# A change to a kernel

A Trainium2 kernel in raw Bass. Each change is traced through the code before it is run; then its result is given, and at the end why.

## The inputs

From the reference program:

~~~python
D_MODEL = 1024
BATCH = 1
SEQ = 512
DEPTH = 1
CHUNK = 64
D_MIX = D_MODEL
N_GROUPS = 4
GROUP_W = D_MIX // N_GROUPS
HEAD_DIM = 64
FOX_HEADS = GROUP_W // HEAD_DIM
FOX_DH = HEAD_DIM
Q_BLOCK = 128
FOX_BIAS_INIT = 2.0
GDN_HEADS = GROUP_W // HEAD_DIM
GDN_DK = HEAD_DIM
GDN_DV = HEAD_DIM
GDN_CONV = 4
HG_HEADS = GROUP_W // HEAD_DIM
HG_DK = HEAD_DIM
HG_DV = HEAD_DIM
HG_KW = HG_HEADS * HG_DK
GLA_HEADS = GROUP_W // HEAD_DIM
GLA_DV = HEAD_DIM
GLA_DK = HEAD_DIM // 2
GLA_KW = GLA_HEADS * GLA_DK
GLA_RANK = 16
GLA_NORM = 16.0
LA_BLOCK = 16
D_FF = ((8 * D_MODEL // 3 + 255) // 256) * 256
FFN_CONV = 3
EPS = 1e-6
IN_SIZES = (
    3 * GROUP_W, FOX_HEADS,
    3 * GROUP_W, GDN_HEADS, GDN_HEADS, GROUP_W,
    HG_KW, HG_KW, GROUP_W, GROUP_W,
    2 * GLA_KW, GROUP_W, GLA_RANK, GROUP_W,
)
IN_COLS = sum(IN_SIZES)
DEPTH_2 = 2
N_CONV_LAYERS = DEPTH_2 // 2
N_MLA_LAYERS = DEPTH_2 - N_CONV_LAYERS
CONV_WIDTH = 3
V_HEAD_DIM = 128
N_HEADS = D_MODEL // V_HEAD_DIM
def setup_inputs(seed=0):
    out = dict(first_inputs(seed))
    for name, value in second_inputs(seed + 1).items():
        if name != "x":
            out[name + "_2"] = value
    return out
def setup_inputs(seed=0):
    import zlib
    import numpy as np
    out = dict(_drawn_inputs(seed))
    spreads = {}
    factors = {'fox_b_f': 17.342,
     'gla_b_gk': 4.251,
     'ffn_conv_b': 3.886,
     'conv_norm_g_2': 4.487,
     'conv_ffn_norm_g_2': 27.13,
     'kv_norm_g_2': 40.593,
     'kv_latent_norm_g_2': 47.072,
     'mla_norm_g_2': 41.852,
     'mla_q_norm_g_2': 41.572,
     'mla_ffn_norm_g_2': 39.276,
     'final_norm_g_2': 7.994}
    for name, (base, spread) in spreads.items():
        noise = np.random.default_rng([zlib.crc32(name.encode()), seed]).standard_normal(out[name].shape)
        drawn = base * np.exp(spread * noise) if base else spread * noise
        out[name] = jnp.asarray(drawn.astype(out[name].dtype))
    for name, factor in factors.items():
        out[name] = (out[name] * factor).astype(out[name].dtype)
    return out
~~~

## The kernel

This version passes the check below. Parts that the changes do not touch are left out, as marked.

~~~python
import numpy as np
import concourse.bass as bass
from concourse import mybir
from contextlib import ExitStack
F32 = mybir.dt.float32
F32R = mybir.dt.float32r
I32 = mybir.dt.int32
ALU = mybir.AluOpType
ACT = mybir.ActivationFunctionType
AX = mybir.AxisListType
P = 128
T = 512
# ... lines 13 to 92 left out
FIRST = {}
# ... lines 94 to 104 left out
        add("w_in", "w_in", KT, [(0, c, P)])
    for i in range(8):
        add("w_in", "w_in", KT, [(0, hg + P * i, P)])
    for i in (2, 3, 0, 1, 4, 5):
        add("w_in", "w_in", KT, [(0, P * i, P)])
    for i in range(KT):
        add("w_out", "w_out", KT, [(0, P * i, P)])
    def ffn(stage, up, down):
        for i in range(FT):
            add(stage + "_up", up, KT, [(0, P * i, P)])
            add(stage + "_up", up, KT, [(0, FF + P * i, P)])
        for i in range(KT):
            for k0, k in THIRDS:
                add(stage + "_down", down, k, [(k0 * P, P * i, P)])
    ffn("ffn1", "w_up", "w_down")
    for i in range(KT):
        for part in range(3):
            add("conv_in", "conv_w_in_2", KT, [(0, part * D + P * i, P)])
    for i in range(KT):
        add("conv_out", "conv_w_out_2", KT, [(0, P * i, P)])
    ffn("ffn2", "conv_ffn_w13_2", "conv_ffn_w2_2")
    for c in [0, P, P + 64]:
        add("dkv", "w_dkv_2", KT, [(0, c, P)])
    for i in range(3):
        add("dq", "mla_w_dq_2", KT, [(0, P * i, P)])
    for part in range(2):
        for g in range(2):
            add("ukv", "w_ukv_2", 2, [(0, (4 * g + h) * 256 + part * P, P) for h in range(4)])
    for g in range(2):
        add("uq", "mla_w_uq_2", 3, [(0, 192 * (4 * g + h) + P, 64) for h in range(4)])
        for p in range(2):
            add("uq", "mla_w_uq_2", 3, [(0, 192 * (4 * g + 2 * p + h), P) for h in range(2)])
    for i in range(KT):
        add("w_o", "mla_w_o_2", KT, [(0, P * i, P)])
    ffn("ffn3", "mla_ffn_w13_2", "mla_ffn_w2_2")
_units()
LOADED = []
_sum = [0] * RAW
for _u, (_n, _k, _c, _pieces) in enumerate(UNITS):
    _sum[_u % RAW] += 16 * len(_pieces)
    LOADED.append(_sum[_u % RAW])
class Steps:
    def __init__(self, sems, known):
        self.sems, self.known = sems, known
        self.count = dict.fromkeys(sems, 0)
        self.at, self.banks, self.ring, self.last = {}, {}, 0, {}
    def step(self, engine, name):
        assert name not in self.at, name
        self.count[engine] += 1
        self.at[name] = (engine, self.count[engine])
        return self.sems[engine], 1
    def after(self, name):
        if self.known is None:
            return self.sems["dve"], 1
        engine, value = self.known.at[name]
        return self.sems[engine], value
    def take_bank(self, key, n):
        b = self.ring % n
        self.ring += 1
        self.banks[key] = b
        before = self.last.get(b)
        self.last[b] = key
        return b, before
    def bank(self, key):
        return self.known.banks[key] if self.known else 0
TILE0, NORM0, PAIR0, GATED0, XPART0 = {}, {}, {}, {}, {}
_tiles = _pairs = _gates = 0
for _s in ["w_out", "ffn1_up", "ffn1_down", "conv_in", "conv_out", "ffn2_up", "ffn2_down", "w_o", "ffn3_up", "ffn3_down"]:
    TILE0[_s] = _tiles
    if _s == "conv_in" or _s.endswith("_up"):
        _n = KT if _s == "conv_in" else FT
        PAIR0[_s], GATED0[_s] = _pairs, _gates
        _tiles += (3 if _s == "conv_in" else 2) * _n
        _pairs += _n
        _gates += 0 if _s == "conv_in" else _n
    else:
        NORM0[_s] = KT * len(NORM0)
        _tiles += KT
for _s in ["norm2_g", "conv_norm_g_2", "conv_ffn_norm_g_2", "kv_norm_g_2", "mla_norm_g_2", "mla_ffn_norm_g_2",
           "final_norm_g_2"]:
# ... lines 185 to 191 stand in the diff
X_SUMS = ("t1", "t2", "t3", "t4")
XREAD0 = {_s: (KT - 1) * _n for _n, _s in enumerate(["norm2_g", "mla_norm_g_2", "mla_ffn_norm_g_2"])}
def build(nc, A, cst_d, out_d, known):
    ctx = ExitStack()
    with ctx:
        def sb(name, shape, dt=F32, c=ctx):
            return c.enter_context(nc.sbuf_tensor(name, shape, dt))
        def sem(name):
            return ctx.enter_context(nc.semaphore(name))
        xT = sb("xT", [P, KT, T])
        xhi = sb("xhi", [P, KT, T], F32R)
        xlo = sb("xlo", [P, KT, T], F32R)
        raw = sb("raw", [P, RAW, UNIT])
        whi = sb("whi", [P, PARTS, UNIT], F32R)
        wlo = sb("wlo", [P, PARTS, UNIT], F32R)
        cst = sb("cst", [P, NCONST])
        pcol = sb("pcol", [P, NPCOL])
        gbias = sb("gbias", [P, 4])
        sq = sb("sq", [P, 2, T])
        ssq = sb("ssq", [P, T])
        rs = sb("rs", [P, T])
        xg = sb("xg", [P, 2, T])
        stat = sb("stat", [P, 4, 4])
        credit = sb("credit", [P, 112])
        ps = ctx.enter_context(nc.psum_tensor("ps", [P, 8, T], F32))
        NRING = 6
        def acc(tile):
            return ps[:, tile % 2, :]
        def ring(b):
            return ps[:, 2 + b, :]
        def C(name):
            at, n = _COLS[name]
            return cst[:, at:at + n]
        def par(name, k=0):
            return pcol[:, _ROWS[name][0] + k:_ROWS[name][0] + k + 1]
        def tile_of(buf, m):
            return buf[:, bass.ds(m, 1), :].rearrange("p o t -> p (o t)")
        S = Steps({e: sem(f"{e}_steps") for e in ("pe", "act", "dve", "pool")}, known)
        step, after = S.step, S.after
        unit_loaded = [sem(f"unit_loaded{i}") for i in range(RAW)]
        hi_split, lo_split, unit_used = sem("hi_split"), sem("lo_split"), sem("unit_used")
        acc_free = sem("acc_free")
        x_hi, x_lo, squared, summed = sem("x_hi"), sem("x_lo"), sem("squared"), sem("summed")
        tap_done, tap2_done, conv_done, gated = sem("tap_done"), sem("tap2_done"), sem("conv_done"), sem("gated")
        prod_done, prod_hi, prod_lo = sem("prod_done"), sem("prod_hi"), sem("prod_lo")
        x_read = sem("x_read")
        sums_made, sums_hi, sums_lo = sem("sums_made"), sem("sums_hi"), sem("sums_lo")
        block_done, block_kept, block_added = sem("block_done"), sem("block_kept"), sem("block_added")
        S.sems["acc_free"] = acc_free
        x_loaded = [sem(f"x_loaded{i}") for i in range(TT)]
        cst0_loaded, cst_loaded = sem("cst0_loaded"), sem("cst_loaded")
        rows_loaded, small_loaded, x_again = sem("rows_loaded"), sem("small_loaded"), sem("x_again")
        pos_loaded, stored = sem("pos_loaded"), sem("stored")
        v, a, g, t_ = nc.vector, nc.scalar, nc.gpsimd, nc.tensor
        def f32(ap):
            return ap.bitcast(F32)
        def pe_ring(pe, key):
            b, before = S.take_bank(key, NRING)
            if before is not None:
                pe.wait_ge(*after(f"{before} taken"))
            return ring(b)
        def full(eng, key):
            eng.wait_ge(*after(f"{key} full"))
            return ring(S.bank(key))
        def unit_view(buf, u):
            _, kt, n, _ = UNITS[u]
            return buf[:, u % (RAW if buf is raw else PARTS), 0:kt * n].rearrange("p (k c) -> p k c", c=n)
        def is_past(u, i, per):
            return u + (per * i if isinstance(i, int) else 0) >= len(UNITS)
        def in_loop(value, i, per):
            return value if i is None else value + per * i
        def load_unit(sp, u):
            name, kt, n, pieces = UNITS[u]
            if u >= RAW:
                sp.wait_ge(lo_split, u - RAW + 1)
            at = 0
            for r0, c0, m in pieces:
                dst = unit_view(raw, u)[:, :, at:at + m]
                src = A[name][r0:r0 + kt * P, c0:c0 + m].rearrange("(k p) c -> p k c", p=P)
                sp.dma_start(dst, src).then_inc(unit_loaded[u % RAW], 16)
# ... lines 272 to 284 left out
        def split_hi(act, u, i=None, per=0):
# ... lines 286 to 289 left out
            if u >= PARTS:
                act.wait_ge(unit_used, in_loop(u - PARTS + 1, i, per))
# ... lines 292 to 303 left out
        def product(pe, u, tile, i=None, per=0, x=(xhi, xlo), k0=0, start=True, stop=True, ready=None, cols=0,
# ... lines 305 to 315 left out
            if ks is None or ks[1] == kt:
                last.then_inc(*(step("pe", full) if full else (unit_used, 1)))
        def pe_sum(pe, name, n0):
            out = pe_ring(pe, f"{name} sum")
            pe.wait_ge(summed, n0 + KT + 2)
# ... lines 321 to 329 left out
        def dve_scale(dve, name, tiles, src, gain, hi, lo, rstd, r, before=None, unit=None):
# ... lines 331 to 360 left out
        def act_regain(act, name, k, used):
            if k < KT - 1:
                act.wait_ge(x_read, XREAD0[name] + k + 1)
            else:
                act.wait_ge(unit_used, used)
# ... lines 366 to 380 left out
        def pe_residual(pe, stage, thirds, x, ready, order=None):
            per, np_, tiles = round_of(thirds)
            parts = THIRDS if thirds else ((0, KT),)
            n0 = TILE0[stage]
            regained = x[0] is xhi
            def body(i, last, begin=0):
                for j in range(begin, per):
                    m, part = divmod(j, np_)
                    reads = last and j == per - 1
                    if part == 0:
                        pe.wait_ge(acc_free, n0 + m + 1 + tiles * i)
                    product(pe, FIRST[stage] + j, m, i, per, x, parts[part][0], part == 0, part == np_ - 1,
                            ready if m == 0 else None, order=None if reads else order, reads=reads)
            if x[0] is c_hi:
                for m, ks in ((0, (0, KT - 1)), (1, (0, KT // 2)), (0, (KT - 1, KT)), (1, (KT // 2, KT))):
                    if ks[0] == 0:
                        pe.wait_ge(acc_free, n0 + m + 1)
# ... lines 398 to 403 left out
        def act_residual(act, stage, thirds, gain, following=None):
            per, np_, tiles = round_of(thirds)
            r0, n0 = NORM0[stage], TILE0[stage]
            def square(i, m):
                act.wait_ge(acc_free, n0 + m + 3 + tiles * i)
                act.wait_ge(summed, r0 + m + 1 + tiles * i)
                a.activation(sq[:, m % 2, :], tile_of(xT, m + tiles * i), ACT.Square).then_inc(squared, 1)
            def body(i, begun):
                for j in range(per):
# ... lines 413 to 418 left out
                    if begun and j == per - 1:
                        act.wait_ge(acc_free, n0 + m + 3 + tiles * i)
# ... lines 421 to 428 left out
        def dve_residual(dve, stage, thirds, gain, following=None):
            per, np_, tiles = round_of(thirds)
            n0 = TILE0[stage]
            def body(i, begun):
                for j in range(per):
                    if begun and j == per - 1:
                        dve_regain(dve, begun, range(5))
                    if j % np_ == np_ - 1:
                        m = j // np_
                        dve.wait_ge(unit_used, FIRST[stage] + j + 1 + per * i)
                        x = tile_of(xT, m + tiles * i)
                        v.tensor_tensor(x, acc(m), x, ALU.add).then_inc(acc_free, 1)
# ... lines 441 to 445 left out
                    if j % np_ == np_ - 1 and gain:
                        dve.wait_ge(acc_free, n0 + m + 3 + tiles * i)
# ... lines 448 to 473 left out
        def pe_up(pe, stage, name, gain, residual):
            n0 = TILE0[stage]
            def body(i, first):
                for j in range(4):
                    pe.wait_ge(acc_free, n0 + j + 1 + 4 * i)
# ... lines 479 to 484 left out
        def act_up(act, stage, conv, h_hi, zS, yg, yu):
            u0, p0, n0 = FIRST[stage], PAIR0[stage], TILE0[stage]
            a.preload_act_table_set("silu_and_others")
            with act.Fori(0, FT // 2) as i:
                for j in range(4):
# ... lines 490 to 492 left out
                    if conv:
                        mt = m + FT * is_up
                        act.wait_ge(prod_done, p0 + pair + 1 + 2 * i)
                        act.wait_ge(acc_free, n0 + j + 3 + 4 * i)
# ... lines 497 to 500 left out
                            a.activation(yg[:, pair, :], yg[:, pair, :], ACT.Silu).then_inc(gated, 1)
                    elif not is_up:
                        act.wait_ge(acc_free, n0 + j + 3 + 4 * i)
                        a.activation(yg[:, pair, :], zS[:, 0, :], ACT.Silu).then_inc(gated, 1)
                    if is_up:
                        act.wait_ge(prod_done, p0 + pair + 3 + 2 * i)
                        a.activation(tile_of(h_hi, m), xg[:, pair, :], ACT.Copy).then_inc(prod_hi, 1)
        def dve_up(dve, stage, conv, rstd, zS, yg, yu):
            u0, p0, n0 = FIRST[stage], PAIR0[stage], TILE0[stage]
            dve.wait_ge(*after(rstd))
            with dve.Fori(0, FT // 2) as i:
                for j in range(4):
                    pair, is_up = j // 2, j % 2
                    z = zS[:, is_up, :]
                    dve.wait_ge(unit_used, u0 + j + 1 + 4 * i)
                    if conv:
                        dve.wait_ge(conv_done, j + 1 + 4 * i)
                    else:
                        dve.wait_ge(prod_done, p0 + pair + 2 + 2 * i)
                    v.tensor_tensor(z, acc(j), rs[:, :], ALU.mult).then_inc(acc_free, 1)
                    split_lo(dve, u0 + j + 2, i, 4)
                    dve.wait_ge(acc_free, n0 + j + 3 + 4 * i)
                    if conv:
                        y, mt = (yu if is_up else yg)[:, pair, :], pair + 2 * i + FT * is_up
                        dve.wait_ge(tap_done, j + 1 + 4 * i)
                        v.scalar_tensor_tensor(y[:, 1:T], z[:, 0:T - 1], ffn_w(1, mt), y[:, 1:T], ALU.mult,
                                               ALU.add).then_inc(tap2_done, 1)
                        dve.wait_ge(tap2_done, j + 1 + 4 * i)
                        v.scalar_tensor_tensor(y[:, 2:T], z[:, 0:T - 2], ffn_w(0, mt), y[:, 2:T], ALU.mult,
                                               ALU.add).then_inc(conv_done, 1)
                    if is_up:
                        if conv:
                            dve.wait_ge(conv_done, j + 3 + 4 * i)
                        dve.wait_ge(gated, GATED0[stage] + pair + 1 + 2 * i)
                        dve.wait_ge(prod_lo, p0 + pair + 1 + 2 * i)
                        v.tensor_tensor(xg[:, pair, :], yg[:, pair, :], yu[:, pair, :] if conv else z,
                                        ALU.mult).then_inc(prod_done, 1)
        def nth(stage, i, s, each):
            return each * (SEVENS * SEVEN0[stage] + s + (0 if i is None else PATTERN.count(True) * i))
        def in_pairs(value, i):
            return in_loop(value, i, len(PATTERN))
        def in_units(value, i):
            return in_loop(value, i, 2 * len(PATTERN))
        def w_part(buf, more, u, name):
            g0, u0 = buf[:, u % PARTS, :], buf[:, (u + 1) % PARTS, :]
            return {"g0": g0[:, 0:HU], "g1": g0[:, HU:UNIT], "s3": u0[:, 0:HU], "u1": u0[:, HU:UNIT],
                    "s1": more[:, 0, :], "s2": more[:, 1, :], "s4": more[:, 2, :]}[name]
        def x_part(name):
            if name in X_SUMS:
                n = X_SUMS.index(name)
                return [b[:, n, :, :] for b in (t_hi, t_lo)]
            k0, c0 = {"x11": (0, 0), "x21": (4, 0), "x22": (4, HT)}[name]
            return [b[:, k0:k0 + 4, c0:c0 + HT] for b in (xhi, xlo)]
        def seven_bank(stage, n):
            b, at = {"m1": (0, 0), "m6": (1, 0), "m2": (1, HT), "m5": (2, 0), "m3": (3, 0), "m7": (4, 0), "m4": (5, 0)}[n]
            return ring(S.bank(f"{stage} bank{b}"))[:, at:at + HT]
        def pair_bank(stage, odd, j):
            return ring(S.bank(f"{stage} bank{j}")) if odd else acc(j)
        def pe_pair(pe, stage, u, i, odd, ready=None, also=None):
            n0 = TILE0[stage]
            for j in range(2):
                if i is not None or u:
                    pe.wait_ge(acc_free, in_units(n0 + u, i))
                else:
                    pe.wait_ge(acc_free, n0 + j + 1)
                product(pe, FIRST[stage] + u + j, j, i, 2 * len(PATTERN), ready=None if j else ready,
                        out=pair_bank(stage, odd, j))
                if also and j == 0:
                    also()
        def pe_seven(pe, stage, u, i, s):
            n0, b0 = TILE0[stage] + u, nth(stage, i, s, 4)
            u += FIRST[stage]
            def multiply(n, w, x):
                (xh, xl), wh, wl = x_part(x), w_part(whi, w_hi, u, w), w_part(wlo, w_lo, u, w)
                for k in range(4):
                    cols = slice(k * P, (k + 1) * P)
                    last = passes(seven_bank(stage, n), wh[:, cols], wl[:, cols], xh[:, k, :], xl[:, k, :],
                                  k == 0, k == 3)
                return last
            pe.wait_ge(acc_free, in_units(n0 + 1, i))
            pe.wait_ge(sums_lo, nth(stage, i, s, 2) + 2)
            multiply("m1", "g0", "x11").then_inc(block_done, 1)
            multiply("m6", "s2", "t2")
            multiply("m5", "s1", "t1").then_inc(block_done, 1)
            multiply("m2", "g1", "x21").then_inc(unit_used, 1)
            pe.wait_ge(lo_split, in_units(u + 1, i))
            multiply("m3", "s4", "x22").then_inc(block_done, 1)
            pe.wait_ge(lo_split, in_units(u + 2, i))
            pe.wait_ge(acc_free, in_units(n0 + 2, i))
            multiply("m7", "s3", "t3").then_inc(block_done, 1)
            multiply("m4", "u1", "t4").then_inc(unit_used, 1)
        def pe_up_seven(pe, stage, name, gain, residual):
            n0 = TILE0[stage]
            pe_pair(pe, stage, 0, None, False, parts_of(gain), lambda: pe_sum(pe, name, NORM0[residual]))
            for n in range(NRING):
                pe_ring(pe, f"{stage} bank{n}")
                S.at[f"{stage} bank{n} taken"] = ("acc_free", n0 + 2 * FT + 2)
            pe_pair(pe, stage, 2, None, True)
            for n in X_SUMS:
                pe.wait_ge(*after(f"{stage} {n} lo"))
            with pe.Fori(0, ROUNDS) as i:
                for n, special in enumerate(PATTERN):
                    if special:
                        pe_seven(pe, stage, 4 + 2 * n, i, sum(PATTERN[:n]))
                    else:
                        pe_pair(pe, stage, 4 + 2 * n, i, False)
            for odd in range(2):
                pe_pair(pe, stage, LAST_PAIRS + 2 * odd, None, odd)
        def act_x_sums(act, stage, gain):
            act.wait_ge(unit_used, FIRST[stage])
            act.wait_ge(acc_free, TILE0[stage] + 2)
            for k in range(4):
                last = a.activation(tf["t3"][:, k, :], xT[:, k, HT:T], ACT.Copy, scale=par(gain, k))
            last.then_inc(*step("act", f"{stage} x12"))
            act.wait_ge(*after(f"{stage} d1"))
            for k in range(4):
                last = a.activation(tf["t1"][:, k, :], tf["t1"][:, k, :], ACT.Copy, scale=par(gain, k))
            last.then_inc(*step("act", f"{stage} t1"))
        def act_x_sums_hi(act, stage, names):
            for n in names:
                act.wait_ge(*after(f"{stage} {n}"))
                a.activation(t_hi[:, X_SUMS.index(n), :, :], tf[n], ACT.Copy).then_inc(*step("act", f"{stage} {n} hi"))
        def dve_x_difference(dve, stage):
            dve.wait_ge(unit_used, FIRST[stage])
            dve.wait_ge(acc_free, TILE0[stage] + 2)
            v.tensor_tensor(tf["t1"], xT[:, 0:4, HT:T], xT[:, 0:4, 0:HT],
                            ALU.subtract).then_inc(*step("dve", f"{stage} d1"))
        def dve_x_sum(dve, stage, gain, name):
            c0, less, ready = {"t3": (HT, "t3", "x12"), "t2": (HT, "t1", "t1"), "t4": (0, "t2", "t2")}[name]
            dve.wait_ge(*after(f"{stage} {ready}"))
            for k in range(4):
                last = v.scalar_tensor_tensor(tf[name][:, k, :], xT[:, 4 + k, c0:c0 + HT], par(gain, 4 + k),
                                              tf[less][:, k, :], ALU.mult, ALU.subtract)
            last.then_inc(*step("dve", f"{stage} {name}"))
        def dve_x_sum_lo(dve, stage, n):
            dve.wait_ge(*after(f"{stage} {n} hi"))
            at = X_SUMS.index(n)
            v.tensor_tensor(t_lo[:, at, :, :], tf[n], f32(t_hi[:, at, :, :]),
                            ALU.subtract).then_inc(*step("dve", f"{stage} {n} lo"))
        def act_silu_gate(act, stage, u, i, zS, yg):
            act.wait_ge(acc_free, in_units(TILE0[stage] + u + 3, i))
            a.activation(yg[:, u // 2 % 2, :], zS[:, 0, :], ACT.Silu).then_inc(gated, 1)
        def act_two_sums_hi(act, stage, i, s):
            act.wait_ge(sums_made, nth(stage, i, s, 4) + 2)
            a.activation(w_hi[:, 0:2, :], xg[:, :, :], ACT.Copy).then_inc(sums_hi, 1)
        def act_last_sum_hi(act, stage, u, i, s):
            act.wait_ge(sums_made, nth(stage, i, s, 4) + 4)
            a.activation(w_hi[:, 2, :], raw[:, (FIRST[stage] + u) % RAW, HU:UNIT], ACT.Copy).then_inc(sums_hi, 1)
        def act_pair(act, stage, n, i, zS, yg):
            special, following = PATTERN[n], PATTERN[(n + 1) % len(PATTERN)]
            u, s, per = 4 + 2 * n, sum(PATTERN[:n]), 2 * len(PATTERN)
            b0 = nth(stage, i, s, 4)
            if special:
                act.wait_ge(sums_made, b0 + 3)
            split_hi(act, FIRST[stage] + u + 1, i, per)
            if special:
                act.wait_ge(block_done, b0 + 1)
                act.wait_ge(acc_free, in_units(TILE0[stage] + u + 1, i))
                a.activation(kept["m1"], seven_bank(stage, "m1"), ACT.Copy).then_inc(block_kept, 1)
                if following:
                    act.wait_ge(block_done, b0 + 2)
            if following:
                act_two_sums_hi(act, stage, i, s + special)
            split_hi(act, FIRST[stage] + u + 2, i, per)
            if special and following:
                act.wait_ge(block_done, b0 + 3)
                act_last_sum_hi(act, stage, u + 2, i, s + special)
            act_silu_gate(act, stage, u, i, zS, yg)
            if following and not special:
                act_last_sum_hi(act, stage, u + 2, i, s + special)
        def act_begin_seven(act, stage, name, gain):
            a.preload_act_table_set("natural_log_exp_and_others")
            act_x_sums(act, stage, gain)
            split_hi(act, FIRST[stage] + 2)
            act_rstd(act, name, D, rs[:, :], table=False)
        def act_up_seven(act, stage, h, h_hi, zS, yg):
            u0 = FIRST[stage]
            a.preload_act_table_set("silu_and_others")
            act_silu_gate(act, stage, 0, None, zS, yg)
            act_x_sums_hi(act, stage, ("t1",))
            split_hi(act, u0 + 3)
            act_x_sums_hi(act, stage, ("t3", "t2"))
            split_hi(act, u0 + 4)
            act_silu_gate(act, stage, 2, None, zS, yg)
            act_x_sums_hi(act, stage, ("t4",))
            with act.Fori(0, ROUNDS) as i:
                for n in range(len(PATTERN)):
                    act_pair(act, stage, n, i, zS, yg)
            u = LAST_PAIRS
            split_hi(act, u0 + u + 1)
            for j, tiles in enumerate((range(0, 6), range(6, 12), range(12, 17), range(17, 21))):
                for m in tiles:
                    act_product_hi(act, stage, m, h, h_hi)
                split_hi(act, u0 + u + j + 2)
                if j % 2 == 0:
                    act_silu_gate(act, stage, u + j, None, zS, yg)
            act_product_hi(act, stage, FT - 1, h, h_hi)
        def act_product_hi(act, stage, m, h, h_hi):
            act.wait_ge(prod_done, PAIR0[stage] + m + 3)
            a.activation(h_hi[:, m, :], h[:, m, :], ACT.Copy).then_inc(prod_hi, 1)
        def pool_products_late(pool, stage, h, h_hi, h_lo):
            for m in range(FT):
                pool.wait_ge(prod_hi, PAIR0[stage] + m + 1)
                g.tensor_tensor(h_lo[:, m, :], h[:, m, :], f32(h_hi[:, m, :]), ALU.subtract).then_inc(prod_lo, 1)
        def dve_w_sums(dve, stage, u, i, s):
            u += FIRST[stage]
            per, s0 = 2 * len(PATTERN), nth(stage, i, s, 4)
            gate, up = raw[:, u % RAW, :], raw[:, (u + 1) % RAW, :]
            for n in range(2):
                dve.wait_ge(unit_loaded[(u + n) % RAW], in_loop(LOADED[u + n], i, 16 * per // RAW))
            v.tensor_tensor(xg[:, 0, :], up[:, 0:HU], up[:, HU:UNIT], ALU.add).then_inc(sums_made, 1)
            dve.wait_ge(sums_made, s0 + 1)
            v.tensor_tensor(xg[:, 1, :], xg[:, 0, :], gate[:, 0:HU], ALU.subtract).then_inc(sums_made, 1)
            v.tensor_tensor(up[:, 0:HU], gate[:, 0:HU], up[:, 0:HU], ALU.subtract).then_inc(sums_made, 1)
        def dve_two_sums_lo(dve, stage, i, s):
            dve.wait_ge(sums_hi, nth(stage, i, s, 2) + 1)
            v.tensor_tensor(w_lo[:, 0:2, :], xg[:, :, :], f32(w_hi[:, 0:2, :]), ALU.subtract).then_inc(sums_lo, 1)
        def dve_gate_lo(dve, stage, u, i, s):
            u += FIRST[stage]
            part = raw[:, u % RAW, HU:UNIT]
            dve.wait_ge(hi_split, in_units(u + 1, i))
            v.tensor_tensor(wlo[:, u % PARTS, :], raw[:, u % RAW, :], f32(whi[:, u % PARTS, :]),
                            ALU.subtract).then_inc(sums_lo, 1)
            dve.wait_ge(sums_lo, nth(stage, i, s, 2) + 2)
            v.tensor_tensor(part, part, xg[:, 1, :], ALU.subtract).then_inc(sums_made, 1)
        def dve_last_sum_lo(dve, stage, u, i, s):
            dve.wait_ge(sums_hi, nth(stage, i, s, 2) + 2)
            v.tensor_tensor(w_lo[:, 2, :], raw[:, (FIRST[stage] + u) % RAW, HU:UNIT], f32(w_hi[:, 2, :]),
                            ALU.subtract).then_inc(lo_split, 1)
        def dve_up_unit(dve, stage, u, i, j, odd, zS):
            dve.wait_ge(unit_used, in_units(FIRST[stage] + u + j + 1, i))
            dve.wait_ge(prod_done, in_pairs(PAIR0[stage] + u // 2 + 2, i))
            v.tensor_tensor(zS[:, j, :], pair_bank(stage, odd, j), rs[:, :], ALU.mult).then_inc(acc_free, 1)
        def dve_product(dve, stage, u, i, h, zS, yg):
            dve.wait_ge(acc_free, in_units(TILE0[stage] + u + 4, i))
            dve.wait_ge(gated, in_pairs(GATED0[stage] + u // 2 + 1, i))
            v.tensor_tensor(tile_of(h, in_pairs(u // 2, i)), yg[:, u // 2 % 2, :], zS[:, 1, :],
                            ALU.mult).then_inc(prod_done, 1)
        def dve_pair(dve, stage, n, i, h, zS, yg):
            special, following = PATTERN[n], PATTERN[(n + 1) % len(PATTERN)]
            u, s, per = 4 + 2 * n, sum(PATTERN[:n]), 2 * len(PATTERN)
            u0, b0, a0 = FIRST[stage] + u, nth(stage, i, s, 4), nth(stage, i, s, 7)
            split_lo(dve, u0 + 1, i, per)
            if following:
                dve_w_sums(dve, stage, u + 2, i, s + special)
            if special:
                dve.wait_ge(block_kept, nth(stage, i, s, 1) + 1)
                dve.wait_ge(unit_used, in_units(u0 + 1, i))
                v.tensor_tensor(kept["u2"], seven_bank(stage, "m6"), kept["m1"], ALU.add).then_inc(block_added, 1)
                v.tensor_tensor(zS[:, 0, 0:HT], seven_bank(stage, "m2"), kept["m1"], ALU.add).then_inc(block_added, 1)
                dve.wait_ge(block_added, a0 + 1)
                v.tensor_tensor(kept["u4"], seven_bank(stage, "m5"), kept["u2"], ALU.add).then_inc(block_added, 1)
            if following:
                dve_two_sums_lo(dve, stage, i, s + special)
            if not special:
                dve_up_unit(dve, stage, u, i, 0, 0, zS)
            if following:
                dve_gate_lo(dve, stage, u + 2, i, s + special)
            else:
                split_lo(dve, u0 + 2, i, per)
            if special:
                dve.wait_ge(block_done, b0 + 3)
                dve.wait_ge(block_added, a0 + 3)
                v.tensor_tensor(zS[:, 0, HT:T], seven_bank(stage, "m3"), kept["u4"], ALU.add).then_inc(block_added, 1)
                dve.wait_ge(block_added, a0 + 4)
                v.tensor_tensor(zS[:, 0, :], zS[:, 0, :], rs[:, :], ALU.mult).then_inc(acc_free, 1)
            if following:
                dve_last_sum_lo(dve, stage, u + 2, i, s + special)
            if special:
                dve.wait_ge(block_done, b0 + 4)
                v.tensor_tensor(kept["u3"], seven_bank(stage, "m7"), kept["u2"], ALU.add).then_inc(block_added, 1)
                dve.wait_ge(block_added, a0 + 5)
                v.tensor_tensor(zS[:, 1, HT:T], seven_bank(stage, "m5"), kept["u3"], ALU.add).then_inc(block_added, 1)
                dve.wait_ge(unit_used, in_units(u0 + 2, i))
                v.tensor_tensor(zS[:, 1, 0:HT], seven_bank(stage, "m4"), kept["u3"], ALU.add).then_inc(block_added, 1)
                dve.wait_ge(block_added, a0 + 7)
                v.tensor_tensor(zS[:, 1, :], zS[:, 1, :], rs[:, :], ALU.mult).then_inc(acc_free, 1)
            else:
                dve_up_unit(dve, stage, u, i, 1, 0, zS)
            dve_product(dve, stage, u, i, h, zS, yg)
        def dve_up_seven(dve, stage, gain, rstd, h, zS, yg):
            u0 = FIRST[stage]
            dve_x_difference(dve, stage)
            dve_x_sum(dve, stage, gain, "t3")
            dve_x_sum(dve, stage, gain, "t2")
            split_lo(dve, u0 + 2)
            dve.wait_ge(*after(rstd))
            dve_up_unit(dve, stage, 0, None, 0, 0, zS)
            dve_x_sum(dve, stage, gain, "t4")
            dve_up_unit(dve, stage, 0, None, 1, 0, zS)
            split_lo(dve, u0 + 3)
            dve_product(dve, stage, 0, None, h, zS, yg)
            dve_x_sum_lo(dve, stage, "t1")
            dve_x_sum_lo(dve, stage, "t3")
            dve_up_unit(dve, stage, 2, None, 0, 1, zS)
            split_lo(dve, u0 + 4)
            dve_x_sum_lo(dve, stage, "t2")
            dve_up_unit(dve, stage, 2, None, 1, 1, zS)
            dve_product(dve, stage, 2, None, h, zS, yg)
            dve_x_sum_lo(dve, stage, "t4")
            with dve.Fori(0, ROUNDS) as i:
                for n in range(len(PATTERN)):
                    dve_pair(dve, stage, n, i, h, zS, yg)
            u = LAST_PAIRS
            split_lo(dve, u0 + u + 1)
            for n in range(4):
                odd, j = divmod(n, 2)
                dve_up_unit(dve, stage, u + 2 * odd, None, j, odd, zS)
                split_lo(dve, u0 + u + n + 2)
                if j:
                    dve_product(dve, stage, u + 2 * odd, None, h, zS, yg)
        def pool_products(pool, stage, n, h_hi, h_lo):
            p0 = PAIR0[stage]
            with pool.Fori(0, n // 2) as i:
                for m in range(2):
                    pool.wait_ge(prod_hi, p0 + m + 1 + 2 * i)
                    g.tensor_tensor(tile_of(h_lo, m + 2 * i), xg[:, m, :], f32(tile_of(h_hi, m + 2 * i)),
                                    ALU.subtract).then_inc(prod_lo, 1)
        def pe_conv_in(pe):
            n0 = TILE0["conv_in"]
            def body(i, first):
                for j in range(12):
                    pe.wait_ge(acc_free, n0 + j + 1 + 12 * i)
                    product(pe, FIRST["conv_in"] + j, j, i, 12,
                            ready=parts_of("conv_norm_g_2") if first and j == 0 else None)
                    if first and j == 0:
                        pe_sum(pe, "conv norm", NORM0["ffn1_down"])
            body(0, True)
            with pe.Fori(1, KT // 4) as i:
                body(i, False)
        def act_conv_in(act, h_hi, zS, yS):
            u0, p0 = FIRST["conv_in"], PAIR0["conv_in"]
            with act.Fori(0, KT // 4) as i:
                for j in range(12):
                    m, part = divmod(j, 3)
                    split_hi(act, u0 + j + 2, i, 12)
                    if part == 2:
                        act.wait_ge(acc_free, TILE0["conv_in"] + j + 3 + 12 * i)
# ... lines 839 to 843 left out
        def dve_conv_in(dve, bS, cS, zS, yS, r2):
            u0, p0, n0 = FIRST["conv_in"], PAIR0["conv_in"], TILE0["conv_in"]
# ... lines 846 to 848 left out
            with dve.Fori(0, KT // 4) as i:
                for j in range(12):
                    m, part = divmod(j, 3)
                    z, y = zS[:, m % 2, :], yS[:, m % 2, :]
                    dve.wait_ge(unit_used, u0 + j + 1 + 12 * i)
                    if part == 0:
                        dve.wait_ge(prod_done, p0 + m + 1 + 4 * i)
                    if part < 2:
                        v.tensor_tensor((bS, cS)[part][:, m % 2, :], acc(j), (rs, r2)[part][:, :],
                                        ALU.mult).then_inc(acc_free, 1)
                        split_lo(dve, u0 + j + 2, i, 12)
                        continue
                    dve.wait_ge(acc_free, n0 + j + 2 + 12 * i)
                    v.tensor_tensor(z, cS[:, m % 2, :], acc(j), ALU.mult).then_inc(acc_free, 1)
# ... lines 863 to 866 left out
                    dve.wait_ge(acc_free, n0 + j + 3 + 12 * i)
# ... lines 868 to 908 left out
        def pool_init(pool):
            for n, s in enumerate((acc_free, summed, prod_done, prod_lo, conv_done)):
# ... lines 911 to 1005 left out
        def act_copy_in(act, u, dst, scale=1.0):
            act.wait_ge(unit_used, u + 1)
# ... lines 1008 to 1066 left out
        def dve_gate_in(dve):
            dve.wait_ge(small_loaded, 16 * N_SMALL)
            dve.wait_ge(unit_used, 7)
# ... lines 1070 to 1117 left out
        def act_gdn_tap(act, i):
            act.wait_ge(unit_used, i + 1)
# ... lines 1120 to 1711 left out
        def act_hg_unit(act, n):
# ... lines 1713 to 1720 left out
            act.wait_ge(unit_used, u + 1)
# ... lines 1722 to 1982 left out
        def pe_mla(pe):
# ... lines 1984 to 2007 left out
            for gr in range(2):
                pe.wait_ge(lo_split, u + 2 + gr + 1)
                wh, wl = (unit_view(b, u + 2 + gr) for b in (whi, wlo))
                for t in range(TT):
# ... lines 2012 to 2016 left out
                    last.then_inc(*(step("pe", f"v{gr}{t} full") if t < TT - 1 else (unit_used, 1)))
# ... lines 2018 to 2051 left out
        def act_mla(act):
# ... lines 2053 to 2071 left out
            for h in range(NH2):
                act.wait_ge(*after(f"kn{h} full") if h % 4 < 3 else (unit_used, u + h // 4 + 1))
# ... lines 2074 to 2080 left out
            for gr in range(2):
                for t in range(TT):
                    act.wait_ge(*after(f"v{gr}{t} full") if t < TT - 1 else (unit_used, u + 2 + gr + 1))
# ... lines 2084 to 2092 left out
            for gr in range(2):
                for p in range(2):
                    i = 2 * gr + p
                    act.wait_ge(*after(f"qp{i} full") if p == 0 else (unit_used, u + 3 * gr + 1))
# ... lines 2097 to 2099 left out
                for p in range(2):
                    for hh in range(2):
                        h = 4 * gr + 2 * p + hh
                        act.wait_ge(*after(f"qn{h} full") if hh == 0 else (unit_used, u + 3 * gr + p + 2))
# ... lines 2104 to 2147 left out
        def dve_mla(dve):
            dve.wait_ge(*after("mla norm rstd"))
            u = FIRST["dkv"]
            for i in range(3):
                if i == 2:
                    dve_regain(dve, "mla_norm_g_2", range(5))
                dve.wait_ge(unit_used, u + i + 1)
# ... lines 2155 to 2161 left out
            for i in range(3):
                dve.wait_ge(unit_used, u + i + 1)
# ... lines 2164 to 2202 left out
        def pe_final(pe):
            for half, t in HALVES:
# ... lines 2205 to 2211 left out
                if half and t >= 2:
                    out = acc(t)
                    pe.wait_ge(acc_free, TILE0["ffn3_down"] + KT + t - 1)
# ... lines 2215 to 2455 left out
        def _(dve):
# ... lines 2457 to 2488 left out
            def in_chunks(c):
                if c == 0:
                    split_lo(dve, 16)
                    dve_silu(dve, "gla g1", mixT[:, 7, :])
# ... lines 2493 to 2569 left out
    arrays.update(params=params, constants=constants())
# ... lines 2571 to 2581 left out
~~~

## The check

Each version is built for the chip and then run in the instruction-level simulator with its race detector on. The run must end, and the outputs must be finite and agree with the reference within bounds. A version can fail by a data race, a semaphore race, a deadlock, NaN or inf, wrong values, a read of memory that it has not written, or a refusal by the build. The simulator fills memory that was never written with NaN and refuses most reads of bytes that still belong to an earlier tile.

## Change 1, to the kernel above

~~~diff
--- before.py
+++ after.py
@@ -185,7 +185,7 @@
     XPART0[_s] = KT * len(XPART0)
 HU, HT = UNIT // 2, T // 2
 LAST_PAIRS = 2 * FT - 4
-PATTERN = (False, True)
+PATTERN = (False, True, True, False, True, True)
 ROUNDS = (FT - 4) // len(PATTERN)
 SEVENS = ROUNDS * sum(PATTERN)
 SEVEN0 = {"ffn2_up": 0, "ffn3_up": 1}
~~~

### Trace

1. The diff has one hunk, `PATTERN = (False, True)` → `(False, True, True, False, True, True)`. It alters the order of ordinary and seven-product pairs in ffn2_up and ffn3_up. Through `len` and `sum` it also alters `ROUNDS`, `SEVENS`, `nth`, `in_units` and `in_pairs`. Among the semaphores involved are acc_free, sums_made, sums_hi, sums_lo, block_done, block_kept, block_added, lo_split, hi_split and unit_used. Among the buffers are xg, w_hi, w_lo, kept, zS and ring banks 2..7.

2. Counts: D_FF = 2816, so FT = 22. `ROUNDS` goes from 18/2 = 9 to 18/6 = 3 with no remainder, and 4 + 3·12 = 40 = `LAST_PAIRS`. `SEVENS` goes from 9 to 12. `nth` uses `PATTERN.count(True)` = 4 per round, and ffn3 starts at 12 sevens. These agree.

3. Do static slots stay fixed across a trip? The old stride was 4 units and the new one is 12. The definitions of RAW and PARTS are left out, but any size dividing 4 divides 12. The load increment `16 * per // RAW` also scales exactly in that case. `u // 2 % 2` stays fixed because a round has 6 pairs. No fault here.

4. The new adjacency is special after special: n = 1→2 and n = 4→5. Sums first. `dve_w_sums` for the next pair overwrites xg. The earlier ACT read of xg was closed by the DVE wait on sums_hi in `dve_two_sums_lo`. ACT rewrites w_hi[0:2] only after `block_done, b0 + 2` (m6 and m5 done), and w_hi[2] only after b0 + 3 (m3 done). The w_lo writes follow through sums_hi. sums_made runs +1..+4 per seven, all from DVE in order.

5. Is kept["m1"] overwritten too early? ACT waits `acc_free` at TILE0+u+1. The baseline comes from `pe_up`, where tile j waits n0+j+1 because tile j−2 must be free, so tile t complete gives TILE0+t+3. TILE0+u+1 therefore means tile u−2, the previous pair's gate, is finished. The two adds that read kept["m1"] precede that gate multiply on the in-order DVE queue. This one is closed.

6. Can a special after a special deadlock? For n = 1, round 0 (u = 6): DVE posts sums_made for u = 8, then waits block_kept. PE's m1 needs only sums_lo and acc_free from earlier work. ACT keeps m1, waits m5, makes two high sums and splits unit 8. DVE continues with the low sums and the gate low part. ACT waits m3, which needs lo_split for unit 6, given a pair earlier. Nothing waits in a circle.

7. Which PSUM banks are rewritten by the second special, u = 8, round 0? PE waits `in_units(n0 + 1, i)` = TILE0+9, meaning tile 6 (gate of u = 6) is finished. It also waits sums_lo for this seven. That increment comes from `dve_gate_lo`, which stands even before the u = 6 gate multiply. PE then issues m1 to bank0, m6 to bank1[0:HT], and m5 to "bank2". The wait for TILE0+10 (tile 7) comes only before m7.

8. Are all reads of the old bank2 over at TILE0+9? The first read, `kept["u4"], seven_bank(stage, "m5")`, comes before the gate multiply, so yes for that. The second is `zS[:, 1, HT:T], seven_bank(stage, "m5"), kept["u3"]`. DVE issues it after the gate's acc_free increment, after `dve_last_sum_lo`, and after waiting `block_done, b0 + 4`. Its completion is covered by the up multiply's acc_free, TILE0+10.

9. Does another signal close it? PE's lo_split wait for u+1 stands after m5 and m2, and that lo_split is given before the second m5 read anyway. block_done is PE's own increment. block_kept and block_added are not waited on by PE. Nothing orders DVE's second m5 read before PE's new m5 write, which hits the same columns of the same bank. As the Trainium skill's PSUM page says, TensorE and VectorE on one bank and quadrant at once is a collision.

10. Why did the old pattern hold? The seven after an ordinary pair waited for that pair's gate tile, which DVE computes after the whole previous seven. Now the wait reaches only the middle of the previous seven.

11. Remaining banks: bank0 was read by ACT before DVE's block_kept wait. bank1 and bank3 reads precede the gate multiply. bank4 (m7) and bank5 (m4) are rewritten after TILE0+u+2. Only bank2 is open. The same gap occurs at n = 4→5 and in every round.

12. The forecast is a data race on ring bank2 between VectorE's late m5 read and the next seven's m5 matmuls. If timing happened to favour DVE, the values would still be right, but the accesses remain unordered. No deadlock or bad count comes earlier.

Verdict before the run: it fails with a data race (chance of passing: 6 in 100).

### Result

The version failed with a data race.

~~~text
PsumBankConflict: PSUM bank conflict (core 0): DVE READ(ps) and the earlier PE WRITE(ps) both use PSUM bank 6, partitions 0-31, and nothing orders them: the earlier instruction is PE instruction #4956 and engine DVE is only synchronized with PE instructions through #4919.
Prior Instruction I-5994 :  PE Matmult out=[dt.float32@ps_set+3072:[[4096, 128], [1, 256]]] in=[dt.float32r@t_hi_set:[[4096, 128], [1, 256]], dt.float32r@w_hi_set:[[1536, 128], [1, 128]]] start_tensor_calc=True stop_tensor_calc=False tile_size=(128, 128) tile_position=(0, 0) 
Current Instruction I-13420 : DVE TensorTensor wait:S[block_added]>=R[DVE_tmp_13417] out=[dt.float32@zS3_set+768:[[1024, 128], [1, 256]]] in=[dt.float32@ps_set+3072:[[4096, 128], [1, 256]], dt.float32@sq_set+768:[[1024, 128], [1, 256]]] op=AluOpType.add  update:S[block_added]++1
~~~

## Trying a fix

Steps 8 and 9 found it. Bank 6 at `ps_set+3072` is "bank2": PE #4956 is the next seven's m5 (`t_hi`, `w_hi` at offset 0), and DVE I-13420 writes `zS[:, 1, HT:T]`. PE's m5 must wait for the previous up multiply, so the `acc_free` wait before m7 moves there.

~~~diff
--- before.py
+++ after.py
@@ -582,4 +582,5 @@
             multiply("m1", "g0", "x11").then_inc(block_done, 1)
             multiply("m6", "s2", "t2")
+            pe.wait_ge(acc_free, in_units(n0 + 2, i))
             multiply("m5", "s1", "t1").then_inc(block_done, 1)
             multiply("m2", "g1", "x21").then_inc(unit_used, 1)
@@ -587,5 +588,4 @@
             multiply("m3", "s4", "x22").then_inc(block_done, 1)
             pe.wait_ge(lo_split, in_units(u + 2, i))
-            pe.wait_ge(acc_free, in_units(n0 + 2, i))
             multiply("m7", "s3", "t3").then_inc(block_done, 1)
             multiply("m4", "u1", "t4").then_inc(unit_used, 1)
~~~

The awaited multiply follows the late m5 read on VectorE, so every m5 write is ordered behind it, and m7 and m4 stay covered because they come later on PE. The new risk is a circle. The previous up multiply needs only the previous seven's products and high sums that ScalarE makes from them, none of the new m5, so none closes. No count changes. What remains is a second overlap in the left-out lines. Chance of passing: 90 in 100.

The patched version passed the check.

The patched version passed, so the run confirms the moved `acc_free` wait and shows no circle; it was not run on a chip. The patch cures the fault and gives up the overlap of m5, m2 and m3 with the previous seven's late adds. A PE wait on `block_added` for that read would order less, so "must wait for the previous up multiply" is too strong. That ScalarE makes the high sums "from them" is false: they are copies of weight sums in `xg` and `raw`, and the products only gate some of those copies. The "only" is false too: on VectorE, waits on `unit_loaded` and `hi_split` for the next units also stand before that multiply, but none of them needs the new m5.

## Why change 1 failed

The deciding rule is bank exclusion between engines, which the Trainium skill's PSUM page gives and the message applies: a TensorE write that overlaps a VectorE read in one bank and quadrant is a `PSUM_COLLISION`, in which the reader mostly gets wrong data. The two accesses here also use the same columns, so a chip could give wrong values even without an overlap in time, when the new m5 is written before the old one is read. Before the change, an ordinary pair stood between sevens, and its gate multiply, which PE awaits before m1, followed all of the earlier seven's reads on VectorE.

The trace in hindsight. The forecast was right, by the real cause. Steps 7 to 9 decided it, and they hold: the recount gives TILE0+9 for tile 6 and TILE0+10 for tile 7. Step 5 leaned on queue order, and it holds: the gate multiply's `acc_free` increment follows the two adds on VectorE. Step 3 rested on the left-out values of RAW and PARTS. The patched version keeps the pattern, so its counts and strides are sound under the check.

To carry over. When a reordering lets a phase follow another of its own kind, compare the semaphore value awaited before each PSUM bank's first rewrite with the last read of that bank in the preceding phase, including second reads. If a repair reorders matmuls, recheck each reader that relied on a later matmul's increment.
